# A change to a kernel

A Trainium2 kernel in raw Bass. Each change is traced through the code before it is run; then its result is given, and at the end why.

## The inputs

From the reference program:

~~~python
D_MODEL = 1024
BATCH = 1
SEQ = 128
DEPTH = 2
DEC_BATCH = 1
DEC_SEQ = 512
PAST_LEN = 128
GRID_W = 64
CHUNK = 128
N_EVEN = (DEPTH + 1) // 2
N_ODD = DEPTH // 2
N_SUB = 3
D_FF = 2816
EPS = 1e-6
ROPE_THETA = 10000.0
A_GROUPS = 4
A_DIM = 128
A_WIDTH = A_GROUPS * A_DIM
B_HEADS = 8
B_KV = 2
HEAD_DIM = 64
B_WIDTH = B_HEADS * HEAD_DIM
IN_EVEN = 2 * A_WIDTH + B_WIDTH + 2 * B_KV * HEAD_DIM
MIX_EVEN = A_WIDTH + B_WIDTH
EVEN_SPLITS = (A_WIDTH, 2 * A_WIDTH, 2 * A_WIDTH + B_WIDTH, 2 * A_WIDTH + B_WIDTH + B_KV * HEAD_DIM)
C_HEADS = 4
C_DK = 128
C_DV = 128
C_WIDTH = C_HEADS * C_DV
N_DIR = 2
N_GATES = N_DIR * 2 * C_HEADS
D_GROUPS = 4
D_DIM = 128
D_WIDTH = D_GROUPS * D_DIM
IN_ODD = 2 * C_HEADS * C_DK + 2 * C_WIDTH + N_GATES + D_WIDTH
MIX_ODD = C_WIDTH + D_WIDTH
ODD_SPLITS = (C_HEADS * C_DK, 2 * C_HEADS * C_DK, 2 * C_HEADS * C_DK + C_WIDTH,
              2 * C_HEADS * C_DK + 2 * C_WIDTH, 2 * C_HEADS * C_DK + 2 * C_WIDTH + N_GATES)
~~~

The reference program's inputs, by name, type and shape:

~~~text
x_prompt: float32 [1, 128, 1024]
x_sample: float32 [1, 512, 1024]
c: float32 [1, 1024]
cache_k: float32 [1, 1, 128, 2, 64]
cache_v: float32 [1, 1, 128, 2, 64]
state_C: float32 [1, 1, 2, 4, 128, 128]
state_n: float32 [1, 1, 2, 4, 128]
state_m: float32 [1, 1, 2, 4]
c_ctx: float32 [1024]
norm_gain: float32 [2, 3, 1024]
w_mod: float32 [2, 1024, 9216]
b_mod: float32 [2, 9216]
ffn_w_in: float32 [2, 2, 1024, 5632]
ffn_w_out: float32 [2, 2, 2816, 1024]
w_in_even: float32 [1, 1024, 1792]
w_out_even: float32 [1, 1024, 1024]
spatial_w: float32 [1, 4, 128, 128]
spatial_b: float32 [1, 4, 128]
sgu_gain: float32 [1, 4, 128]
q_gain: float32 [1, 64]
k_gain: float32 [1, 64]
w_in_odd: float32 [1, 1024, 2576]
b_gate_odd: float32 [1, 2, 2, 4]
w_out_odd: float32 [1, 1024, 1024]
~~~

## The kernel

This version passes the check below. Parts that the changes do not touch are left out, as marked.

~~~python
import concourse.bass as bass
from concourse import mybir
from contextlib import ExitStack
import numpy as np
F32 = mybir.dt.float32
F32R = mybir.dt.float32r
ALU = mybir.AluOpType
ACT = mybir.ActivationFunctionType
AX = mybir.AxisListType
P = 128
D = 1024
KT = D // P
# ... lines 13 to 15 left out
TT = T // P
# ... lines 17 to 28 left out
FT = D_FF // P
CHUNKS = (8, 8, 6)
CHUNK_PARTS = 4
DOUBLES = FT // 2
ITEMS = 7
HK = KT // 2
PLAIN_ITEMS = 4
FFN_ITEMS = PLAIN_ITEMS + (DOUBLES - 1) * ITEMS + len(CHUNKS) * KT
# ... lines 37 to 56 left out
def trunk(nc, a, out):
    with ExitStack() as ctx:
# ... lines 59 to 75 left out
        hid_hi = place("hid_hi", [P, CHUNKS[0], T], F32R)
        hid_lo = place("hid_lo", [P, CHUNKS[0], T], F32R)
# ... lines 78 to 104 left out
        HB, HD_AT, WORK = place.at["b_hi"], place.at["hid_hi"], place.at["work"]
# ... lines 106 to 118 left out
        y_rows = place("y_rows", [P, TT, D], at=HB)
# ... lines 120 to 125 left out
        bank = [bank2[i // 2][:, i % 2, :] for i in range(8)]
# ... lines 127 to 138 left out
        x_turned = sem("x_turned")
        x_kept_act = sem("x_kept_act")
# ... lines 141 to 156 left out
        lo_ready = sem("lo_ready")
        w_used = sem("w_used")
# ... lines 159 to 180 left out
        x_updated = sem("x_updated")
# ... lines 182 to 188 left out
        tail_part = sem("tail_part")
        tail_updated = sem("tail_updated")
# ... lines 191 to 195 left out
        stored = sem("stored")
# ... lines 197 to 260 left out
        def early_done(eng, p):
            if p == 7:
                eng.wait_ge(w_used, EU + 8 + 1)
# ... lines 264 to 284 left out
        def tokens_ready(eng, group, t):
            if t == TT - 1:
                eng.wait_ge(w_used, (OU + 5 if group == ODD_VALUES else LAST_UNIT[group]) + 1)
            else:
                eng.wait_ge(tok_ready, (TT - 1) * group + t + 1)
        def u_tile_ready(eng, m):
            if m == 0:
                eng.wait_ge(u_gate_ready, 1)
            else:
                eng.wait_ge(w_used, EU + N_TOK_UNITS + m)
# ... lines 295 to 412 left out
        def odd_tile_ready(eng, f):
# ... lines 414 to 416 left out
            else:
                eng.wait_ge(w_used, OU + unit + 1)
# ... lines 419 to 427 left out
        def chunk_of(d):
            return d // CHUNK_PARTS
        def last_of_chunk(d):
            return d == DOUBLES - 1 or d % CHUNK_PARTS == CHUNK_PARTS - 1
# ... lines 432 to 435 left out
        def doubles_until(c):
            return min(CHUNK_PARTS * (c + 1), DOUBLES)
        def in_ev(f, d, t):
            return FFN_AT[f] + items_before(d) + KT * chunk_of(d) + t
        def out_ev(f, c, u):
            return FFN_AT[f] + items_before(doubles_until(c)) + KT * c + u
        def in_slot(d, t):
            return (items_before(d) + KT * chunk_of(d) + (chunk_of(d) == 2) + t) % RING
        def out_slot(c, u):
            return (items_before(doubles_until(c)) + KT * c + c + u) % RING
        def pairs_before(f, d):
            return 2 * ((DOUBLES - 1) * f + d - 1)
        def part_number(f, d, t):
            return ITEMS * ((DOUBLES - 1) * f + d - 1) + t + 1
        def sums_before(f, d):
            return 4 * ((DOUBLES - 1) * f + d - 1)
# ... lines 452 to 466 left out
        def ffn_tables(f):
            for d in range(DOUBLES):
# ... lines 469 to 476 left out
                if last_of_chunk(d):
                    c = chunk_of(d)
                    for i in range(KT // 2):
                        loads(("out", f, c, i), i % 2, out_ev(f, c, 2 * i + 1))
                    for u in range(KT):
                        takes(out_ev(f, c, u), [out_slot(c, u)])
        def mix_tables(first, units):
            for i in range(units):
                loads(first + i, i % 2, first + i)
                takes(first + i, [i % 2 * 2, i % 2 * 2 + 1])
# ... lines 487 to 539 left out
        def out_base(f):
            return len(CHUNKS) * KT * f + KT * ((f > 0) + (f > 2))
# ... lines 542 to 547 left out
        def scaled(kts, hf):
            tile = scaled_a if kts.start < HK else scaled_b
            first = kts.start % HK + (HK if hf == 0 else 0)
            return tile[:, first:first + kts.stop - kts.start, :]
        TAIL = 2
        def squares_before(n):
            return (KT + TAIL) * (n - 1)
        def kept_squares(n, d, hf):
            return squares_before(n) + d + 1 + (0 if hf == 0 else TAIL)
        KEPT_HALF = (KT, KT + TAIL)
# ... lines 558 to 573 left out
            return tile[:, kts.start % HK:kts.start % HK + kts.stop - kts.start, :]
        def mixed(idx, kt, hf):
            return 2 * KT * idx + KT * hf + kt + 1
        raw_half = [w_raw[:, h * 16 * P:(h + 1) * 16 * P] for h in range(2)]
        def operand(d, t):
            place_of = ((0, 0), (0, 1), (1, 0), (1, 1)) if d == 0 else ((0, 0), (0, 1), (1, 0), (1, 0), (0, 0), (1, 0), (1, 1))
            h, g = place_of[t]
            return raw_half[h].rearrange("p (k g c) -> p k g c", k=HK, g=2)[:, :, g, :]
        def out_operand(c, u):
            n = CHUNKS[c]
            return raw_half[u // 2 % 2][:, 0:n * 2 * P].rearrange("p (n c) -> p n c", c=2 * P)[:, :, u % 2 * P:(u % 2 + 1) * P]
        def ring_in(w, q):
            flat = w[:, :, :, :].rearrange("p s n c -> p (s n c)")
            return flat[:, q * 8 * P:(q + 1) * 8 * P].rearrange("p (k c) -> p k c", c=2 * P)
        def ring_out(w, q, n):
            flat = w[:, :, :, :].rearrange("p s n c -> p (s n c)")
            return flat[:, q * 8 * P:q * 8 * P + n * P].rearrange("p (n c) -> p n c", c=P)
        PAIR_BANKS = ((3, 5, 6), (0, 1, 2))
        def role(d, s, name):
            x0, x1, c = PAIR_BANKS[s]
            return bank["ABC".index(name) == 2 and c or ((x0, x1) if d % 2 == 1 else (x1, x0))["AB".index(name)]][:, 0:HALF]
        ITEM_ROLE = "ACBCAAA"
        ITEM_STARTS = (True, True, True, False, False, False, False)
        TAIL_BANKS = ((0, 1), (3, 2))
# ... lines 598 to 603 stand in the diff
            return bank[Y_BANKS[kt % 2][0]][:, (t - 1) * P:t * P]
        PLAIN_BANKS = (((3, 0), (5, 4)), ((6, 2), (7, 1)))
        B12 = "b12"
        def plain_form(k, hf):
            if hf == 1 and k < HK:
                return b_hi[:, 5, k, :], b_lo[:, 1, k, :]
            t = 0 if k < HK else 2 + hf
            return b_hi[:, t, k % HK, :], b_lo[:, t, k % HK, :]
        MIX_NORMS = (1, 4)
        def mod_col(v, layer, kind, kt):
            return mod[:, v, bass.ds((layer * 3 * N_SUB + kind) * KT + kt, 1)]
        def raw_view(kind, slot):
            if kind == "mix":
                return raw_half[slot].rearrange("p (n c) -> p n c", c=P)
            return raw_half[slot].rearrange("p (n c) -> p n c", c=2 * P)[:, :, 0:P]
        def split_view(w, kind, slot):
            if kind == "one":
                return w[:, slot].rearrange("p (k c) q -> p k c q", c=2)[:, :, 0, :]
            return w[:, slot, :, :]
        @block.sync
        def _(sp):
            w_in = a["ffn_w_in"].rearrange("l h (k p) n -> l h p k n", p=P)
            w_out = a["ffn_w_out"].rearrange("l h (k p) n -> l h p k n", p=P)
            w_mod = a["w_mod"].rearrange("l (k p) n -> l p k n", p=P)
            def raw_free(key):
                if RAW_FREE[key] is not None:
                    sp.wait_ge(lo_ready, RAW_FREE[key] + 1)
# ... lines 631 to 639 left out
            def load_out(f, c, i):
                raw_free(("out", f, c, i))
                l, j = divmod(f, 2)
                k0, n = sum(CHUNKS[:c]), CHUNKS[c]
# ... lines 644 to 669 left out
            def ffn(f):
                for d in range(DOUBLES):
                    last, c = last_of_chunk(d), chunk_of(d)
# ... lines 673 to 692 left out
                    if last and d + 1 < DOUBLES:
# ... lines 694 to 697 left out
                    if last and d + 1 < DOUBLES:
                        load_in(f, d + 1, 1)
                    if d + 1 < DOUBLES:
# ... lines 701 to 714 left out
            def even_sp():
# ... lines 716 to 719 left out
                sp.wait_ge(w_used, in_ev(0, DOUBLES - 1, ITEMS - 1) + 1)
                for i, (c0, n) in enumerate(starts):
# ... lines 722 to 730 left out
                    if i == 2:
                        sp.wait_ge(w_used, EU + 1)
# ... lines 733 to 745 left out
            def odd_sp():
# ... lines 747 to 751 left out
                for i, c0 in enumerate((0, 256, K, K + 256, V, V, DD, DD + 256, O, O + 256)):
# ... lines 753 to 756 left out
                    if i == 1:
                        sp.wait_ge(w_used, OU)
# ... lines 759 to 792 left out
            sp.dma_start(small_rows[KT:2 * KT, 2, :], a["c"].rearrange("b (r p) -> (b r) p", p=P)).then_inc(rows_in, 16)
            sp.dma_start(small_rows[2 * KT:8 * KT, 2, :], a["norm_gain"].rearrange("l s (r p) -> (l s r) p", p=P))\
                .then_inc(rows_in, 16)
            sp.dma_start(small_rows[64:68, 2, :], a["sgu_gain"].rearrange("e g p -> (e g) p")).then_inc(rows_in, 16)
            sp.dma_start(small_rows[68:72, 2, :], a["identity"][0:4, :]).then_inc(rows_in, 16)
            def load_first(r):
                for hf in range(2) if r == 2 else (None,):
                    ks = slice(0, KT) if hf is None else slice(HK * hf, HK * (hf + 1))
                    sp.dma_start(mod_first[r][:, ks, :], w_mod[0][:, ks, r * MOD_COLS:(r + 1) * MOD_COLS])\
                        .then_inc(mod_second_half_in if hf == 1 else mod_first_in[r], 16)
            load_first(0)
            load_first(2)
            load_in(0, 0, 0)
            load_first(1)
            load_in(0, 0, 1)
            load_first(3)
            ffn(0)
            even_sp()
            sp.wait_ge(mix_done, A_GROUPS)
            lead_in(1)
            ffn(1)
            lead_in(2)
            ffn(2)
            odd_sp()
# ... lines 817 to 828 stand in the diff
                for i, (w, v) in enumerate(((0, 0), (0, 1), (1, 0))):
                    for o, cols in outs:
                        ins = pe.matmul(o, w3[w], v3[v][cols], start=first and i == 0, stop=last and i == 2,
                                        skip_group_check=onto_read)
                return ins
            def free_parts(f, d, t):
                done = pairs_before(f, d)
                if t == 0:
                    if d == 1:
                        pe.wait_ge(first_silu, 2 * f + 2)
                    else:
                        pe.wait_ge(c11_done, done)
                elif t == 1:
                    if d == 1:
                        pe.wait_ge(silu_done, 22 * f + 2)
                    else:
                        pe.wait_ge(c12_done, done)
                elif t == 2:
                    pe.wait_ge(prod_done, 22 * f + 2 * d)
                elif t == 3:
                    pe.wait_ge(p5_kept, done + 2)
                elif t == 4:
                    pe.wait_ge(p1_kept, done + 2)
            def free_part(f, d, t, s):
                n = pairs_before(f, d) + s + 1
                if t == 0 and s == 1 and d % CHUNK_PARTS == 0:
                    pe.wait_ge(x_updated, out_base(f) + KT * chunk_of(d))
# ... lines 856 to 866 left out
            def plain_part(f, hf, k, g, s):
                t = 2 * (k // HK) + g
                if hf == 0 and k % HK == 0 and s == 0:
                    pe.wait_ge(lo_ready, in_ev(f, 0, t) + 1)
# ... lines 871 to 882 left out
                if hf == 1 and k % HK == HK - 1 and s == 1:
                    ins.then_inc(w_used, 1)
# ... lines 885 to 911 left out
            def item(f, d, t):
                pe.wait_ge(lo_ready, in_ev(f, d, t) + 1)
# ... lines 914 to 916 left out
                for s in range(2):
# ... lines 918 to 920 left out
                    ins.then_inc(first_part if s == 0 else w_used, 1)
            def out_unit(f, c, u):
                pe.wait_ge(lo_ready, out_ev(f, c, u) + 1)
                pairs = 22 * f + sum(CHUNKS[:c + 1])
# ... lines 925 to 928 left out
                else:
                    pe.wait_ge(x_updated, out_base(f) + KT * c + u - 1)
                n, q = CHUNKS[c], out_slot(c, u)
                for k in range(n):
                    if u == 0 and (k == 0 or k >= n - 2):
                        pe.wait_ge(hid_lo_done, pairs - n + max(k, n - 3) + 1)
                    ins = split_product(
                        [(bank[out_banks(u)[hf]][:, 0:HALF], (slice(None), cols)) for hf, cols in halves()],
                        (ring_out(w_hi, q, n)[:, k, :], ring_out(w_lo, q, n)[:, k, :]), (hid_hi[:, k, :], hid_lo[:, k, :]),
                        k == 0, k == n - 1)
                ins.then_inc(w_used, 1)
# ... lines 940 to 970 left out
            def half_sums(n, hf):
                pe.wait_ge(square_added, half_squares(n, hf))
                for i, (first, _, _) in enumerate(SUM_TILES):
                    t0 = hf * HALF + first
                    ins = pe.matmul(token_sums[hf][:, i:i + 1], ss[:, t0:t0 + P], ones[:, 0:1], start=True, stop=True)
                ins.then_inc(sums_ready, 1)
            def spread_inverse(n, hf):
                pe.wait_ge(inverse_ready, 1 + norms_before(n, hf) + 1)
                for i, (first, r0, r1) in enumerate(SUM_TILES):
                    ins = pe.matmul(inverse_of[hf][:, first + r0:first + r1], rms[r0:r1, hf, i:i + 1].to_broadcast([r1 - r0, P]),
                                    ident[r0:r1, r0:r1], start=True, stop=True)
                ins.then_inc(inverse_spread, 1)
            def out_part(f, c, u, hf, midway=None):
                n, q = CHUNKS[c], out_slot(c, u)
                for k in range(n):
                    if midway is not None and k == 2:
                        midway()
                    ins = split_product([(bank[out_banks(u)[hf]][:, 0:HALF], (slice(None), half_of(hf)))],
                                        (ring_out(w_hi, q, n)[:, k, :], ring_out(w_lo, q, n)[:, k, :]),
                                        (hid_hi[:, k, :], hid_lo[:, k, :]), k == 0, k == n - 1)
                return ins
            def out_tail(f, c, n):
                for u in (KT - 2, KT - 1):
                    pe.wait_ge(lo_ready, out_ev(f, c, u) + 1)
                    pe.wait_ge(x_updated, out_base(f) + KT * c + u - 1)
                    out_part(f, c, u, 0).then_inc(tail_part, 1)
# ... lines 997 to 1009 stand in the diff
                        if f == 0:
                            opening_double(halfway)
                        else:
                            first_double(f, norm_before)
                        continue
                    for t in range(ITEMS):
                        item(f, d, t)
# ... lines 1017 to 1026 stand in the diff
                slot = parity(unit)
                pe.wait_ge(lo_ready, unit + 1)
                for ks in (early, late):
                    for i in range(2):
                        if ks is early and i == 1:
                            banks_free()
                        for k in ks:
                            if ks is late and i == 0:
                                late_ready(k)
                            ins = split_product(
                                [(bank[2 * i + hf][:, 0:HALF], (slice(None), k, cols)) for hf, cols in halves()],
                                (w_hi[:, slot, 2 * k + i, :], w_lo[:, slot, 2 * k + i, :]), (hid_hi, hid_lo),
                                k == early[0], k == late[-1])
                        if ks is late:
                            ins.then_inc(out_ready if i == 0 else w_used, 1)
            def out_pair(unit, ready_x, first):
                slot = parity(unit)
                pe.wait_ge(lo_ready, unit + 1)
                for i in range(2):
                    if ready_x + i >= first + 2:
                        pe.wait_ge(x_updated, ready_x + i - 1)
                    for k in range(KT):
                        ins = split_product(
                            [(bank[2 * i + hf][:, 0:HALF], (slice(None), k, cols)) for hf, cols in halves()],
                            (w_hi[:, slot, 2 * k + i, :], w_lo[:, slot, 2 * k + i, :]), (hid_hi, hid_lo), k == 0, k == KT - 1)
                    ins.then_inc(out_ready if i == 0 else w_used, 1)
            def tail_pair(unit, ready_x, n):
                slot = parity(unit)
                pe.wait_ge(lo_ready, unit + 1)
# ... lines 1056 to 1063 left out
                for i in range(2):
                    pe.wait_ge(x_updated, ready_x + i - 1)
                    part(i, 0).then_inc(tail_part, 1)
                part(0, 1).then_inc(out_ready, 1)
                half_sums(n, 0)
                part(1, 1, lambda: spread_inverse(n, 0)).then_inc(w_used, 1)
            def wide_part(unit, group, t, second):
# ... lines 1071 to 1078 left out
                if t == TT - 1:
                    ins.then_inc(w_used, 1)
                elif second:
                    ins.then_inc(tok_ready, 1)
            def key_part(t, kt):
# ... lines 1084 to 1089 left out
                if kt == KT - 1:
                    ins.then_inc(tok_ready if t < TT - 1 else w_used, 1)
            def fresh_token_units():
                pe.wait_ge(lo_ready, EU + 1)
                for kt in range(KT):
# ... lines 1095 to 1100 left out
                    if kt == 0:
                        pe.wait_ge(x_updated, out_base(1) - KT)
                    key_part(1, kt)
                pe.wait_ge(lo_ready, EU + 1 + 1)
# ... lines 1105 to 1116 left out
            def feature_tile(unit, i, banks, last_sem):
                slot = parity(unit)
                if i == 0:
                    pe.wait_ge(lo_ready, unit + 1)
# ... lines 1121 to 1125 left out
            def even_pe():
                fresh_token_units()
                pe.wait_ge(lo_ready, EU + 2 + 1)
                for t in range(TT):
                    wide_part(EU + 2, EVEN_QUERIES, t, True)
                pe.wait_ge(lo_ready, EU + 3 + 1)
# ... lines 1132 to 1137 left out
                pe.wait_ge(lo_ready, EU + 4 + 1)
# ... lines 1139 to 1152 left out
                for m, (u, i) in enumerate(((5, 0), (5, 1), (6, 0), (7, 0))):
# ... lines 1154 to 1171 left out
                    feature_tile(EU + u, i, 4 + 2 * (m % 2), u_gate_ready if m == 0 else w_used)
# ... lines 1173 to 1227 left out
                def early_part(u, p):
# ... lines 1229 to 1231 left out
                    if p % 8 == 0:
                        pe.wait_ge(lo_ready, unit + 1)
# ... lines 1234 to 1243 left out
                    ins.then_inc(w_used if p == 7 else out_ready, 1)
# ... lines 1245 to 1256 left out
                pe.wait_ge(lo_ready, EU + 10 + 1)
                for i, d in enumerate(LATE):
                    slot = parity(EU + 9) if d >= HK else parity(EU + 10)
                    if i >= 2:
                        pe.wait_ge(x_updated, out_base(1) - KT + i - 1)
# ... lines 1262 to 1266 left out
                    ins.then_inc(w_used if i in LATE_W_USED else out_ready, 1)
                tail_pair(EU + 11, out_base(1) - TAIL, 2)
            def odd_pe():
                def fresh_pairs(unit):
                    for hf, cols in halves():
                        for u in range(2):
                            if hf == 0:
                                pe.wait_ge(lo_ready, unit + u + 1)
                            for kt in range(KT):
# ... lines 1276 to 1281 left out
                                for i in range(2):
# ... lines 1283 to 1286 left out
                                    if hf == 1 and kt == KT - 1:
                                        ins.then_inc(tile_ready if i == 0 else w_used, 1)
                def feature_pair(unit, f0, between=None):
                    for i in range(2):
# ... lines 1291 to 1296 left out
                        feature_tile(unit, i, odd_bank(f), tile_ready if i == 0 else w_used)
# ... lines 1298 to 1322 left out
                pe.wait_ge(lo_ready, OU + 4 + 1)
# ... lines 1324 to 1331 left out
                pe.wait_ge(lo_ready, OU + 5 + 1)
# ... lines 1333 to 1371 left out
                def token_transform(g):
                    def turned_by(t, s, rows, table, first, last):
                        return pe.matmul(quarter_bank(g)[:, rows, :], uv[:, t, g, s * P:(s + 1) * P], table,
                                         start=first, stop=last)
# ... lines 1376 to 1492 left out
                for i in range(1, 3):
                    out_pair(OU + 10 + i, out_base(3) - KT + 2 * i, out_base(3) - KT)
                tail_pair(OU + 13, out_base(3) - TAIL, 5)
            pe.wait_ge(consts_in, 16)
            for n in range(2 * TT):
# ... lines 1498 to 1500 left out
                if n >= 4:
                    pe.wait_ge(x_kept_act if n % 2 == 0 else x_kept_dve, (n - 4) // 2 + 1)
# ... lines 1503 to 1505 left out
                ins.then_inc(x_turned, 1)
# ... lines 1507 to 1531 left out
                                    start=True, stop=True)
                ins.then_inc(first_turned, 1)
            pe.wait_ge(silu_ready, 1)
            pe.wait_ge(pick_ready, 1)
            pe.wait_ge(x_kept_act, TT)
            pe.wait_ge(x_kept_dve, TT)
            mod_rows_of(0, bank[FIRST_SUM_BANK[0]])
            for hf in range(2):
                spread_first(hf)
            turn_first(0)
            mod_rows_of(2, bank[FIRST_SUM_BANK[1]])
            turn_first(1)
            def late_mod(step):
                if step == 0:
                    pe.wait_ge(inverse_kept_in[1], 1)
                    mod_rows_of(1, bank[FIRST_SUM_BANK[2]])
                elif step == 1:
                    turn_first(2)
                    mod_rows_of(3, bank[FIRST_SUM_BANK[3]])
                else:
                    turn_first(3)
            ffn(0, late_mod, None, 1)
            even_pe()
            ffn(1, None, 2, 3)
# ... lines 1556 to 1563 stand in the diff
                if REUSE[ev] > 0:
                    act.wait_ge(w_used, REUSE[ev])
            def split_hi(unit, kind):
                act.wait_ge(raw_in[parity(unit)], RAW_COUNT[unit])
                ring_free(unit)
                act.activation(split_view(w_hi, kind, parity(unit)), raw_view(kind, parity(unit)), ACT.Copy).then_inc(hi_ready, 1)
            def item_hi(f, d, t):
                if d == 0:
                    act.wait_ge(raw_in[t // 2], RAW_COUNT["in", f, d, t // 2])
                elif t in (0, 2):
                    act.wait_ge(raw_in[t // 2], RAW_COUNT["in", f, d, t // 2])
                elif t < 6:
                    act.wait_ge(sums_done, sums_before(f, d) + {1: 1, 3: 3, 4: 3, 5: 4}[t])
                ring_free(in_ev(f, d, t))
                act.activation(ring_in(w_hi, in_slot(d, t)), operand(d, t), ACT.Copy).then_inc(hi_ready, 1)
            def out_hi(f, c, u):
                act.wait_ge(raw_in[u // 2 % 2], RAW_COUNT["out", f, c, u // 2])
                ring_free(out_ev(f, c, u))
                act.activation(ring_out(w_hi, out_slot(c, u), CHUNKS[c]), out_operand(c, u), ACT.Copy).then_inc(hi_ready, 1)
            def square(n, i, c, d):
                if i >= 2:
                    act.wait_ge(square_added, squares_before(n) + i - 1)
                act.activation(squares[:, c, :], x[:, d, :], ACT.Square).then_inc(squared, 1)
            def square_half(n, d, hf, x_before):
                if hf == 0:
                    act.wait_ge(tail_updated, TAIL * (n - 1) + d - (KT - TAIL) + 1)
                else:
                    act.wait_ge(x_updated, x_before + d + 1)
# ... lines 1592 to 1599 left out
            def keep_inverse_of(n, hf):
                act.wait_ge(inverse_spread, 2 * n + hf + 1)
                act.activation(ss[:, half_of(hf)], inverse_of[hf], ACT.Copy).then_inc(inverse_kept_in[hf], 1)
# ... lines 1603 to 1625 left out
            def mix_norm(n, unit, x_before):
# ... lines 1627 to 1629 left out
                def rounded(kt, hf):
                    shifted_whole(n, kt, hf)
                    act.activation(h_hi[:, kt, half_of(hf)], scaled(slice(kt, kt + 1), hf)[:, 0, :], ACT.Copy).then_inc(h_hi_ready, 1)
# ... lines 1633 to 1654 left out
            def form_high(n, f, kt, hf):
# ... lines 1656 to 1660 left out
                if kt >= HK:
                    act.activation(b_hi[:, 2 + hf, kt - HK:kt - HK + 1, :], view, ACT.Copy).then_inc(form_hi[2 + hf], 1)
                elif hf == 0:
                    act.activation(b_hi[:, 0, kts, :], view, ACT.Copy).then_inc(form_hi[0], 1)
                else:
                    act.activation(b_hi[:, 5, kts, :], view, ACT.Copy).then_inc(form12_hi, 1)
            def sum_forms(f):
# ... lines 1668 to 1672 left out
                act.activation(b_hi[:, 1, :, :], t1[:, :, :], ACT.Copy).then_inc(form_hi[1], 1)
                act.wait_ge(sums_of_forms_ready, 4 * f + 2)
                act.activation(b_hi[:, 4, :, :], t2[:, :, :], ACT.Copy).then_inc(form_hi[4], 1)
# ... lines 1676 to 1679 left out
                act.wait_ge(w_used, in_ev(f, 0, 2) + 1)
# ... lines 1681 to 1685 left out
                act.wait_ge(w_used, in_ev(f, 0, 1) + 1)
                act.activation(b_hi[:, 5, :, :], z12_[:, :, :], ACT.Copy).then_inc(form_hi[5], 1)
                item_hi(f, 1, 3)
            def last_form(f):
                act.wait_ge(sums_of_forms_ready, 4 * f + 4)
                act.activation(b_hi[:, 6, :, :], quadrants(f)[1][:, :, :], ACT.Copy).then_inc(form_hi[6], 1)
# ... lines 1692 to 1721 left out
            def keep_hidden(f, d, s):
                k = 2 * d - sum(CHUNKS[:chunk_of(d)])
                act.wait_ge(prod_done, 22 * f + 2 * d + s + 1)
                act.activation(hid_hi[:, k + s, :], work[:, s, 0:2, :].rearrange("p a b -> p (a b)"), ACT.Copy)\
                    .then_inc(hid_hi_done, 1)
            def part_done(f, d, t, s):
                if s == 0:
                    act.wait_ge(first_part, part_number(f, d, t))
                else:
                    act.wait_ge(w_used, in_ev(f, d, t) + 1)
            def keep_p1(f, d, s):
# ... lines 1733 to 1735 left out
                act.activation(work[:, s, 0, :], role(d, s, "A"), ACT.Copy).then_inc(p1_kept, 1)
            def keep_p5(f, d, s):
# ... lines 1738 to 1740 left out
                act.activation(work[:, s, 2, :], role(d, s, "C"), ACT.Copy).then_inc(p5_kept, 1)
            def keep_u2(f, d, s):
# ... lines 1743 to 1745 left out
                act.activation(work[:, s, 1, :], role(d, s, "A"), ACT.Copy).then_inc(u2_kept, 1)
            def double(f, d):
                last = last_of_chunk(d)
                c = chunk_of(d)
# ... lines 1750 to 1784 left out
            def ffn(f, after):
                for d in range(1, DOUBLES):
                    double(f, d)
                    if not last_of_chunk(d):
                        continue
                    c = chunk_of(d)
                    for u in range(KT):
                        if u < HK:
                            out_hi(f, c, HK + u)
                        elif d + 1 < DOUBLES:
# ... lines 1795 to 1800 left out
                        if d + 1 == DOUBLES and after[0] is not None and u < KT - TAIL:
                            act.wait_ge(x_updated, out_base(f) + KT * c + u + 1)
                            square(after[0], u, u % 2, u)
                x_before = out_base(f) + KT * (len(CHUNKS) - 1)
# ... lines 1805 to 1808 left out
            def mix_squares(n, f, base, unit):
                for d in range(KT - TAIL):
                    if d % 2 == 0 and d >= 2:
                        split_hi(unit + d // 2 + 1, "mix")
                    act.wait_ge(x_updated, base + d + 1)
# ... lines 1814 to 1817 left out
            def even_act():
# ... lines 1819 to 1849 left out
                act.activation(spatial_t[:, :, :], bank[0][:, :].rearrange("p (g q) -> p g q", g=A_GROUPS), ACT.Copy)\
# ... lines 1851 to 1856 left out
                def keep_spatial(g):
                    act.wait_ge(spatial_gated, g + 1)
                    act.activation(hid_hi[:, g, :], u_gate[:, g, :], ACT.Copy).then_inc(spatial_hi, 1)
                def keep_turn(n):
                    act.wait_ge(turned, n + 1)
                    turned_out(lambda dst, src: act.activation(dst, src, ACT.Copy, scale=1.0 if n < 4 else -HD ** -0.5), n)\
# ... lines 1863 to 1873 left out
                def keep_turned(i):
# ... lines 1875 to 1877 left out
                    act.activation(prob_t[:, i % PROBS, 0:n], bank2[2][:, :, :].rearrange("p a b -> p (a b)")[:, 0:n],
                                   ACT.Copy).then_inc(prob_kept, 1)
# ... lines 1880 to 1889 left out
                for u in range(PAIRS + 2):
# ... lines 1891 to 1899 left out
                    if u >= 2 and (u - 2) % (NH // 2) == NH // 2 - 1:
                        t = (u - 2) // (NH // 2)
                        act.wait_ge(att_ready, t + 1)
                        act.activation(hid_hi[:, 4:8, t * P:(t + 1) * P],
                                       bank[6 + t % 2][:, :].rearrange("p (k t) -> p k t", k=4), ACT.Copy).then_inc(att_hi, 1)
                base = out_base(1) - KT
                for i, d in enumerate(LATE):
                    if i == 2:
                        split(11)
                    act.wait_ge(x_updated, base + i + 1)
# ... lines 1910 to 1913 left out
            def odd_act():
                def keep(f):
                    odd_tile_ready(act, f)
                    dst, func = (q_f, ACT.Copy) if f < 4 else (o_f, ACT.Sigmoid)
# ... lines 1918 to 1923 left out
                act.activation(gate_parts[:, :, 0:16], gate_raw[:, :, :], ACT.Copy).then_inc(gate_w_hi, 1)
# ... lines 1925 to 1930 left out
                for hf, cols in halves():
                    ins = act.activation(gate_rows[:, cols], bank[hf][0:32, 0:HALF], ACT.Copy)
# ... lines 1933 to 1945 left out
                for n in range(0, UV, 2):
                    act.wait_ge(uv_ready, n + 1)
                    act.activation(uv[:, n // 2, 0:2, :], bank[n % 4][:, :].rearrange("p (g c) -> p g c", g=2), ACT.Copy)\
                        .then_inc(uv_kept_act, 1)
                for n in range(0, K_TURNS, 2):
                    act.wait_ge(k_turned, n + 1)
                    src = bank[(UV + n) % 4][:, :]
                    if n < TT:
                        act.activation(k_t[:, n, :], src, ACT.Copy).then_inc(k_kept_act, 1)
                    else:
                        act.activation(state[:, n - TT, :, 0:P], src.rearrange("p (h k) -> p h k", h=CH), ACT.Copy)\
                            .then_inc(k_kept_act, 1)
                split(11)
                def token_high(g):
                    act.wait_ge(four_ready, g + 1 if g == 0 else g + 2)
                    act.activation(by_quarter(hid_hi[:, 4 + g, T_CTX:T]), quarter_bank(g), ACT.Copy,
# ... lines 1962 to 1976 left out
                def values(n):
                    if n in STATE_GROUPS:
# ... lines 1979 to 1982 left out
                        for h in range(CH):
                            ins = act.activation(v_w[:, c, h, :], v_one[:, t, h, :], ACT.Copy,
# ... lines 1985 to 1988 left out
                act.activation(hid_hi[:, 4:8, 0:T_CTX], bank[3][:, :].rearrange("p (g t) -> p g t", g=D_GROUPS), ACT.Copy,
# ... lines 1990 to 2005 left out
                for h in range(CH):
                    act.activation(hid_hi[:, h, :], o_f[:, h, :], ACT.Copy).then_inc(c_hi, 1)
                mix_squares(5, 3, out_base(3) - KT, OU + 10)
            for t in range(TT):
                n = 2 * t
                act.wait_ge(x_turned, n + 1)
                act.activation(x[:, 0:4, t * P:(t + 1) * P],
                               bank[n % 4][:, :].rearrange("p (k t) -> p k t", k=4), ACT.Copy).then_inc(x_kept_act, 1)
                act.wait_ge(x_in[(t + 1) // 2], 16)
                if t >= 1:
                    act.wait_ge(sums_ready, t)
                act.activation(squares[:, :, :].rearrange("p a b -> p (a b)")[:, 0:D], x_rows[:, t, :], ACT.Square,
                               accum_out=x_rms[:, t:t + 1]).then_inc(sums_ready, 1)
            act.wait_ge(rows_kept, 1)
            given = rows_t[:, 0:2 * KT].rearrange("p (v k) -> p v k", v=2)
            act.wait_ge(wide_cleared, 1)
            act.activation(wide_c[:, :, 0:2].rearrange("p k v -> p v k"), given, ACT.Silu).then_inc(silu_ready, 1)
            def keep_rows(n):
                act.wait_ge(mod_first_sum, n + 1)
                if n >= 2:
                    act.wait_ge(first_turned, n - 1)
                act.activation(mod_rows[:, n % 2, :], bank[FIRST_SUM_BANK[n]][:, :], ACT.Copy).then_inc(mod_rows_ready, 1)
            act.wait_ge(sums_ready, TT)
            act.activation(x_rms[:, :], x_rms[:, :], ACT.Sqrt, scale=1.0 / D, bias=eps[:, 0:1]).then_inc(rms_ready, 1)
            keep_rows(0)
            for hf in range(2):
                keep_inverse_of(0, hf)
            keep_rows(1)
            opening_norm(keep_rows)
            ffn(0, (1, "mix"))
            even_act()
            ffn(1, (norm_at[2], "in"))
# ... lines 2038 to 2048 stand in the diff
            def split_lo(unit, kind):
                dve.wait_ge(hi_ready, unit + 1)
                dve.tensor_tensor(split_view(w_lo, kind, parity(unit)), raw_view(kind, parity(unit)),
                                  split_view(w_hi, kind, parity(unit)).bitcast(F32), ALU.subtract).then_inc(lo_ready, 1)
            def split_lo_part(unit, part):
                dve.wait_ge(hi_ready, unit + 1)
                ks = slice(part * KT, (part + 1) * KT)
                low, raw, high = (view[:, ks] for view in (split_view(w_lo, "mix", parity(unit)), raw_view("mix", parity(unit)),
                                                           split_view(w_hi, "mix", parity(unit)).bitcast(F32)))
                ins = dve.tensor_tensor(low, raw, high, ALU.subtract)
                if part == 1:
                    ins.then_inc(lo_ready, 1)
            def item_lo(f, d, t):
                dve.wait_ge(hi_ready, in_ev(f, d, t) + 1)
                q = in_slot(d, t)
                dve.tensor_tensor(ring_in(w_lo, q), operand(d, t), ring_in(w_hi, q).bitcast(F32), ALU.subtract).then_inc(lo_ready, 1)
            def out_lo(f, c, u):
                dve.wait_ge(hi_ready, out_ev(f, c, u) + 1)
                q, n = out_slot(c, u), CHUNKS[c]
                dve.tensor_tensor(ring_out(w_lo, q, n), out_operand(c, u), ring_out(w_hi, q, n).bitcast(F32), ALU.subtract)\
                    .then_inc(lo_ready, 1)
            def weight_sum(f, d, i):
                n = sums_before(f, d) + i
# ... lines 2072 to 2075 left out
                else:
                    dve.wait_ge(sums_done, n)
                    dve.wait_ge(lo_ready, in_ev(f, d, (0, 2, 3)[i - 1]) + 1)
# ... lines 2079 to 2081 left out
            def add_pieces(layer, j, d, banks, hfs):
                for hf, v, cols, in_bank in PIECES:
                    if hf in hfs:
                        xs = x[:, d, cols]
                        ins = dve.scalar_tensor_tensor(out=xs, in0=bank[banks[hf]][:, in_bank],
                                                       scalar=mod_col(v, layer, 3 * j + 2, d), in1=xs,
                                                       op0=ALU.mult, op1=ALU.add)
                return ins
            def update_x(unit, layer, j, d, banks):
                if unit is not None:
                    dve.wait_ge(w_used, unit + 1)
                add_pieces(layer, j, d, banks, (0, 1)).then_inc(x_updated, 1)
            def update_first_half(n, layer, j, d, banks):
                dve.wait_ge(tail_part, TAIL * (n - 1) + d - (KT - TAIL) + 1)
                add_pieces(layer, j, d, banks, (0,)).then_inc(tail_updated, 1)
# ... lines 2097 to 2125 left out
            def add_grains(kind, first, n):
                for i in range(first, first + n):
# ... lines 2128 to 2222 left out
            def sum_forms(n, f):
# ... lines 2224 to 2238 left out
                dve.wait_ge(w_used, in_ev(f, 0, 1) + 1)
# ... lines 2240 to 2249 left out
                dve.wait_ge(w_used, in_ev(f, 0, 3) + 1)
# ... lines 2251 to 2309 left out
            def low_hidden(f, d, s):
                k, n = 2 * d - sum(CHUNKS[:chunk_of(d)]), 22 * f + 2 * d
# ... lines 2312 to 2315 left out
            def part_done(f, d, t, s):
                if s == 0:
                    dve.wait_ge(first_part, part_number(f, d, t))
                else:
                    dve.wait_ge(w_used, in_ev(f, d, t) + 1)
# ... lines 2321 to 2334 left out
            def double(f, d):
                last = last_of_chunk(d)
                c = chunk_of(d)
# ... lines 2338 to 2386 left out
                if last and c == len(CHUNKS) - 1:
# ... lines 2388 to 2393 left out
                    out_lo(f, c, 2)
                    out_lo(f, c, 3)
                else:
                    weight_sum(f, d + 1, 3)
            def lead_step(f, d, u):
                if u == 5:
                    weight_sum(f, d, 0)
                item_lo(f, d, u - HK)
                if u == 5:
                    weight_sum(f, d, 1)
                elif u == 6:
                    weight_sum(f, d, 2)
                elif u == 7 and d > 0:
                    weight_sum(f, d, 3)
            def ffn(f, after, fills=lambda: None):
                l, h = divmod(f, 2)
                for d in range(1, DOUBLES):
                    double(f, d)
                    if not last_of_chunk(d):
                        continue
                    c = chunk_of(d)
                    final = d + 1 == DOUBLES
                    tail = final and after[0] is not None
                    added = ADDED[f].get(c)
# ... lines 2418 to 2423 stand in the diff
                        elif not final:
                            lead_step(f, d + 1, u)
                        elif after[1] == "mix":
                            if u == 5:
                                split_lo(FFN_AT[f] + FFN_ITEMS, "mix")
                        elif after[1] == "in":
                            if u == HK:
                                item_lo(f + 1, 0, 0)
                        if added is not None and u + 1 < KT:
                            add_grains(added, sum(ADD_OPS[:u + 1]), ADD_OPS[u + 1])
                        if tail:
                            add_sq(after[0], u, u % 2)
                if after[0] is None:
                    return
                for u in (KT - 2, KT - 1):
                    update_first_half(after[0], l, 2 * h, u, out_banks(u))
                def last_half(u):
                    dve.wait_ge(w_used, out_ev(f, len(CHUNKS) - 1, u) + 1)
                    add_pieces(l, 2 * h, u, out_banks(u), (1,)).then_inc(x_updated, 1)
                if after[1] == "mix":
                    mix_norm(after[0], FFN_AT[f] + FFN_ITEMS + 1, last_half, fills)
                else:
                    norm_by_half(after[0], f + 1, last_half, lambda: item_lo(f + 1, 0, 1))
            def do(ins):
                chain.inc(ins)
                chain.wait()
            def mix_updates(n, layer, unit, f):
                for d in range(KT - TAIL):
# ... lines 2452 to 2461 left out
                for i in range(TAIL):
                    update_first_half(n, layer, 1, KT - TAIL + i, TAIL_BANKS[i])
                def last_half(d):
                    if d == KT - TAIL:
                        dve.wait_ge(out_ready, EVEN_OUT + 4)
                    else:
                        dve.wait_ge(w_used, unit + 3 + 1)
                    add_pieces(layer, 1, d, TAIL_BANKS[d - (KT - TAIL)], (1,)).then_inc(x_updated, 1)
# ... lines 2470 to 2482 left out
            def even_dve():
# ... lines 2484 to 2600 left out
                for u in range(PAIRS + 3):
# ... lines 2602 to 2605 left out
                    if u - 1 in EARLY_OF:
                        p = EARLY_OF[u - 1]
                        early_done(dve, p)
                        add_pieces(0, 1, p // 2, (early_bank(u - 1),) * 2, (p % 2,)).then_inc(early_added, 1)
# ... lines 2610 to 2615 left out
                for i, d in enumerate(LATE):
                    if i == 2:
                        split(11)
                    if i in LATE_W_USED:
                        dve.wait_ge(w_used, LATE_W_USED[i] + 1)
                    else:
                        dve.wait_ge(out_ready, LATE_READY[i])
                    add_pieces(0, 1, d, late_banks(i), (0, 1)).then_inc(x_updated, 1)
# ... lines 2624 to 2626 left out
                for i in range(TAIL):
                    update_first_half(2, 0, 1, KT - TAIL + i, TAIL_BANKS[i])
                def last_half(d):
                    if d == KT - TAIL:
                        dve.wait_ge(out_ready, EVEN_OUT)
                    else:
                        dve.wait_ge(w_used, EU + 11 + 1)
                    add_pieces(0, 1, d, TAIL_BANKS[d - (KT - TAIL)], (1,)).then_inc(x_updated, 1)
# ... lines 2635 to 2858 left out
            for n in range(1, 2 * TT, 2):
                dve.wait_ge(x_turned, n + 1)
# ... lines 2861 to 2907 left out
    after = (k[:, None] > k[None, :]).astype(np.float32)
# ... lines 2909 to 2915 left out
_OUTS = [("y_prompt", (1, T_CTX, D)), ("y_sample", (1, T_LAT, D)),
# ... lines 2917 to 2930 left out
~~~

## The check

Each version is built for the chip and then run in the instruction-level simulator with its race detector on. The run must end, and the outputs must be finite and agree with the reference within bounds. A version can fail by a data race, a semaphore race, a deadlock, NaN or inf, wrong values, a read of memory that it has not written, or a refusal by the build. The simulator fills memory that was never written with NaN and refuses most reads of bytes that still belong to an earlier tile.

## Change 1, to the kernel above

~~~diff
--- before.py
+++ after.py
@@ -598,6 +598,8 @@
         def out_banks(u):
             return (2, 7) if u % 2 == 0 else (0, 1)
         Y_BANKS = ((4, 3), (5, 6))
+        LAST_COLS = slice((KT - 1) * P, KT * P)
+        NORMS = 5
         def y_block(kt, t):
             if t == 0:
                 return bank[Y_BANKS[kt % 2][1]][:, 0:P]
@@ -817,12 +819,14 @@
             lead_in(3)
             ffn(3)
             y_sample = out["y_sample"][0].rearrange("(t p) d -> p t d", p=P)
-            for first, end in ((0, HK), (HK, KT - 1), (KT - 1, KT)):
+            for first, end in ((0, HK), (HK, KT - 2), (KT - 2, KT - 1)):
                 sp.wait_ge(x_kept_act, TT + end)
                 cols = slice(first * P, end * P)
                 sp.dma_start(y_sample[:, :, cols], y_rows[:, 1:TT, cols]).then_inc(stored, 16)
                 sp.dma_start(out["y_prompt"][0][:, cols], y_rows[:, 0, cols]).then_inc(stored, 16)
-            sp.wait_ge(stored, 16 * 6)
+            sp.wait_ge(x_kept_act, TT + KT + 1)
+            sp.dma_start(y_sample[:, :, LAST_COLS], y_rows[:, 1:TT, LAST_COLS]).then_inc(stored, 16)
+            sp.wait_ge(stored, 16 * 8)
         @block.tensor
         def _(pe):
             def split_product(outs, w3, v3, first, last, onto_read=False):
@@ -997,13 +1001,24 @@
                 out_part(f, c, KT - 2, 1).then_inc(w_used, 1)
                 half_sums(n, 0)
                 out_part(f, c, KT - 1, 1, lambda: spread_inverse(n, 0)).then_inc(w_used, 1)
-            def turn_out(kt):
-                pe.wait_ge(x_updated, out_base(3) + (len(CHUNKS) - 1) * KT + kt + 1)
-                if kt >= 2:
+            def turn_out(kt, tiles=range(TT)):
+                if tiles.stop < TT:
+                    pe.wait_ge(tail_updated, TAIL * NORMS + 1)
+                else:
+                    pe.wait_ge(x_updated, out_base(3) + (len(CHUNKS) - 1) * KT + kt + 1)
+                if kt >= 2 and tiles.start == 0:
                     pe.wait_ge(x_kept_act, TT + kt - 1)
-                for t in range(TT):
+                for t in tiles:
                     ins = pe.transpose(y_block(kt, t), x[:, kt, t * P:(t + 1) * P], ident[:, :])
                 ins.then_inc(x_turned, 1)
+            def last_out_unit(f, c, u):
+                pe.wait_ge(lo_ready, out_ev(f, c, u) + 1)
+                pe.wait_ge(x_updated, out_base(f) + KT * c + u - 1)
+                out_part(f, c, u, 0).then_inc(tail_part, 1)
+                turn_out(u - 1)
+                out_part(f, c, u, 1).then_inc(w_used, 1)
+                turn_out(u, range(2))
+                turn_out(u, range(2, TT))
             def ffn(f, halfway=None, norm_before=None, norm_after=None):
                 for d in range(DOUBLES):
                     if d == 0:
@@ -1017,10 +1032,13 @@
                         mod_step(f, d, t)
                     if last_of_chunk(d):
                         tail = d == DOUBLES - 1 and norm_after is not None
-                        for u in range(KT - TAIL if tail else KT):
+                        final = f == 3 and d == DOUBLES - 1
+                        for u in range(KT - TAIL if tail else KT - 1 if final else KT):
                             out_unit(f, chunk_of(d), u)
-                            if f == 3 and d == DOUBLES - 1 and u >= 2:
-                                turn_out(u - 2)
+                            if final and u >= 1:
+                                turn_out(u - 1)
+                        if final:
+                            last_out_unit(f, chunk_of(d), KT - 1)
                         if tail:
                             out_tail(f, chunk_of(d), norm_after)
             def first_out_pair(unit, early, late, banks_free, late_ready):
@@ -1556,8 +1574,6 @@
             ffn(2, None, 3, 4)
             odd_pe()
             ffn(3, None, 5)
-            turn_out(KT - 2)
-            turn_out(KT - 1)
         @block.scalar
         def _(act):
             def ring_free(ev):
@@ -2038,11 +2054,19 @@
             ffn(2, (norm_at[2] + 1, "mix"))
             odd_act()
             ffn(3, (None, None))
-            for kt in range(KT):
+            for kt in range(KT - 1):
                 act.wait_ge(x_turned, 2 * TT + kt + 1)
                 cols = slice(kt * P, (kt + 1) * P)
                 act.activation(y_rows[:, 1:TT, cols], bank[Y_BANKS[kt % 2][0]][:, :].rearrange("p (t c) -> p t c", c=P), ACT.Copy)
                 act.activation(y_rows[:, 0, cols], y_block(kt, 0), ACT.Copy).then_inc(x_kept_act, 1)
+            act.wait_ge(x_turned, 2 * TT + KT)
+            act.activation(y_rows[:, 0, LAST_COLS], y_block(KT - 1, 0), ACT.Copy)
+            act.activation(y_rows[:, 1, LAST_COLS], y_block(KT - 1, 1), ACT.Copy).then_inc(x_kept_act, 1)
+            act.wait_ge(x_kept_act, TT + KT)
+            act.dma_start(out["y_prompt"][0][:, LAST_COLS], y_rows[:, 0, LAST_COLS]).then_inc(stored, 16)
+            act.wait_ge(x_turned, 2 * TT + KT + 1)
+            late_tokens = bank[Y_BANKS[(KT - 1) % 2][0]][:, P:4 * P].rearrange("p (t c) -> p t c", c=P)
+            act.activation(y_rows[:, 2:TT, LAST_COLS], late_tokens, ACT.Copy).then_inc(x_kept_act, 1)
         @block.vector
         def _(dve):
             chain = Count(dve, dve_chain)
@@ -2418,6 +2442,12 @@
                     if added is not None:
                         add_grains(added, 0, ADD_OPS[0])
                     for u in range(KT - TAIL if tail else KT):
+                        if final and not tail and u == KT - 1:
+                            dve.wait_ge(tail_part, TAIL * NORMS + 1)
+                            add_pieces(l, 2 * h, u, out_banks(u), (0,)).then_inc(tail_updated, 1)
+                            dve.wait_ge(w_used, out_ev(f, c, u) + 1)
+                            add_pieces(l, 2 * h, u, out_banks(u), (1,)).then_inc(x_updated, 1)
+                            continue
                         update_x(out_ev(f, c, u), l, 2 * h, u, out_banks(u))
                         if u < HK:
                             out_lo(f, c, HK + u)
~~~

### Trace

1. The diff, hunk by hunk.
 - Names: `LAST_COLS` = columns 896 to 1024, `NORMS = 5`.
 - Sync tail: the store loop now ends at block 6. A wait on `x_kept_act` and a `y_sample` store of the last block follow, and `stored` is awaited at 16 * 8.
 - `turn_out` takes `tiles`, and waits on `tail_updated` when the range stops early.
 - `last_out_unit` is new: `out_part` per half, `tail_part`, `w_used`, and two partial turns of block 7.
 - PE `ffn`: the final chunk runs units 0 to 6, turning block u-1 after unit u, then `last_out_unit`.
 - The two trailing `turn_out` calls are removed.
 - ACT tail: blocks 0 to 6 as before. Block 7 is kept in two stages, with a `y_prompt` DMA on the ACT queue.
 - DVE `ffn`: unit 7 of the final chunk is updated by halves.

2. Sizes. The token axis is 128 + 512 = 640, consistent with `y_rows[:, 1:TT]` feeding the 512-token `y_sample`, so TT = 5 and a half is 320 tokens. Tiles 0 and 1 are tokens 0 to 255, inside the first half. Tile 2 is tokens 256 to 383 and needs both halves. `range(2)` after the first half and `range(2, TT)` after the second cover all five tiles.

3. Are the counts 11 right for `tail_part` and `tail_updated`? Tails with norms are n = 1 (ffn 0), 2 (even mix), 3 (ffn 1), 4 (ffn 2) and 5 (odd mix). Each does two `tail_part` increments, and `update_first_half` increments `tail_updated` twice, giving 10 of each. `last_out_unit` gives `tail_part` 11, which meets `dve.wait_ge(tail_part, TAIL * NORMS + 1)`. DVE then raises `tail_updated` to 11, the value PE awaits. The ffn 3 call has `after[0]` None, so no other increment comes between.

4. Deadlock check on unit 7, with `out_base(3)` = 72 + 16 = 88 and the last chunk starting at 104. PE waits for `x_updated` 110: units 0 to 5 updated, so unit 5's banks 0 and 1 are free. It writes bank 0, then increments `tail_part`. `turn_out(6)` wants `x_updated` 111, which is unit 6 and depends only on that unit's earlier `w_used`. PE then writes bank 1 and increments `w_used` once, as `out_unit` would. DVE adds bank 0 while PE may write bank 1: different banks. Its second-half wait `out_ev(f, c, u) + 1` is met by that single increment. The `continue` skips nothing needed at u = 7: `out_lo` runs only for u < 4, and `add_grains` needs u + 1 < 8. No cycle appears.

5. Earlier turns. After unit 1 PE turns block 0, and so on to block 5 after unit 6. Y banks are (4, 3) for even blocks and (5, 6) for odd ones; output banks are (2, 7) and (0, 1), so they are disjoint. Block 6 waits `x_kept_act` 5 + 5 = 10, meaning blocks 0 to 4 are kept, so banks 4 and 3 are free. Block 7's first call waits 11: block 5 is out of banks 5 and 6. The second call skips this wait, but those banks belong to block 7 by then.

6. The `x_turned` counts. 10 from the opening and 7 from blocks 0 to 6 make 17. `range(2)` gives 18 = 2 * TT + KT, the first ACT wait. `range(2, TT)` gives 19, the second. Both agree.

7. Stores. `x_kept_act` is 12 after block 6, 13 after ACT keeps tile 1, and 14 after the late tokens. The loop's last store waits for 5 + 7 = 12. ACT waits for its own 13 before its `y_prompt` DMA, whose source was written by the preceding ACT activation on the in-order queue. Sync waits for 14 before reading tiles 1 to 4. `stored` receives six increments in the loop, one from ACT and one more from sync: 8 * 16 = 128. Only the full total is awaited, so the mixed queues do no harm.

8. x itself: does the early transpose read bytes that DVE is changing? The first call reads tokens 0 to 255 of block 7, while DVE's second half writes tokens 320 to 639. These are disjoint. Tile 2 waits for `x_updated` 112.

9. Block 7's PSUM. `y_block(7, 0)` is bank 6. `y_block(7, t)` for t = 1 to 4 is bank 5 at columns (t-1)*128. So tile 1 is bank 5 columns 0 to 127, and tiles 2 to 4 are bank 5 columns 128 to 511. ACT, after `x_turned` 18, runs `act.activation(y_rows[:, 1, LAST_COLS], y_block(KT - 1, 1), ACT.Copy)`, a read of bank 5. PE then runs `turn_out(u, range(2, TT))`, writing bank 5. Does anything hold PE until ACT has finished with tile 1?

10. The second call's only wait is `x_updated` 112. `kt >= 2 and tiles.start == 0` is false at start 2, so no `x_kept_act` wait is made. DVE reaches 112 through `w_used` and its own adds; it has no wait on ACT. `w_used` was raised before the first two transposes were issued. No chain leads from ACT's `x_kept_act` 13 to PE's tiles 2 to 4.

11. Do they meet in time? DVE's second half starts while PE is transposing tiles 0 and 1, so `x_updated` 112 can come about when those finish. ACT starts then with bank 6 and reads bank 5 next, while PE writes bank 5. The overlap is likely, not merely allowed. Columns are disjoint, so no bytes clash. But the Trainium skill's PSUM page says a TensorE write and a ScalarE read of one bank and quadrant at the same time collide even at disjoint columns, and that the hardware does not arbitrate. All 128 partitions are used on both sides, so all quadrants are shared.

12. ACT's later read, `late_tokens`, follows `x_turned` 19 and PE's last write there, so it is ordered. Bank 6 is not written again.

13. Weighed up: counts, stores and the unit-7 handshake close. The unordered bank-5 pair stays open, PE writing tiles 2 to 4 against ACT reading tile 1. Any transposed values would still be right by bytes, so the forecast rests on the bank conflict being reported as a race.

Verdict before the run: it fails with a data race (chance of passing: 20 in 100).

### Result

The version failed with a data race.

~~~text
PsumBankConflict: PSUM bank conflict (core 0): PE WRITE(banks4_5) and the earlier Activation READ(banks4_5) both use PSUM bank 5, partitions 0-31, and nothing orders them: the earlier instruction is Activation instruction #1405 and engine PE is only synchronized with Activation instructions through #1401.
Prior Instruction I-21345 : ACT Activation out=[dt.float32@y_rows_92_set+1920:[[5120, 128], [1, 128]]] in=[dt.float32@banks4_5_set+512:[[1024, 128], [1, 128]], 0, 1, 0] func=ActivationFunctionType.Copy  update:S[x_kept_act]++1
Current Instruction I-17863 :  PE Matmult wait:S[x_updated]>=112 out=[dt.float32@banks4_5_set+640:[[1024, 128], [1, 128]]] in=[dt.float32@ident_71_set:[[128, 128], [1, 128]], dt.float32@x_49_set+4736:[[5120, 128], [1, 128]]] start_tensor_calc=True stop_tensor_calc=True is_transpose=True tile_size=(128, 128) tile_position=(0, 0) 
~~~

## Trying a fix

Steps 9 to 11 found it: Activation #1405, reading `banks4_5_set+512` with `x_kept_act` ++1, is tile 1's keep; I-17863, writing +640 behind only `x_updated` >= 112, is tile 2's transpose. Both use bank 5. PE needs `x_kept_act` 13, the count that keep raises, before tiles 2 to 4.

~~~diff
--- before.py
+++ after.py
@@ -1019,4 +1019,5 @@
                 out_part(f, c, u, 1).then_inc(w_used, 1)
                 turn_out(u, range(2))
+                pe.wait_ge(x_kept_act, TT + u + 1)
                 turn_out(u, range(2, TT))
             def ffn(f, halfway=None, norm_before=None, norm_after=None):
~~~

With u = 7 the wait is for 13, raised by ACT's tile 1 keep after `x_turned` 18, which PE has already issued, so no cycle forms. The next increment, to 14, follows `x_turned` 19 and hence this wait. Banks 5 and 6 are then ordered throughout block 7. The remaining risk is a fault hidden behind the first one, perhaps in the new ACT store or the final counts; both recount correctly. Chance of passing: 90 in 100.

The patched version passed the check.

The pass confirms that awaiting `x_kept_act` 13 orders PE's tiles 2 to 4 after ACT's tile 1 read, and that no second fault stops the check; the patched version was not run on a chip. It cures the fault. The early keep, the ACT store and the update by halves stay. Given up is any overlap of the late transposes with ACT's copies of tiles 0 and 1.

## Why change 1 failed

The deciding rule, in the message and the Trainium skill's PSUM page, is bank by quadrant, whatever the columns. That page gives `PSUM_COLLISION` and mostly wrong reader data for overlapping accesses, so a chip is exposed if they overlap; that timing is not run. Before change 1 all five transposes of a block came in one call, and ACT read only after the last.

The trace in hindsight. The forecast was right. Steps 9 and 10 decided it: ACT's tile 1 read and PE's tiles 2 to 4 share bank 5, and `x_updated` 112 brings no order with that read.

Step 13 is false in "Any transposed values would still be right by bytes": by the Trainium skill's PSUM page ACT's colliding read mostly returns wrong data, so tile 1 in `y_rows` could be wrong.

Step 10 overstates "raised before the first two transposes were issued": the code only places the matmul carrying `w_used` ahead of them, and the increment comes on completion.

Step 11's "likely" overlap is a guess about timing. Step 2's half of 320 rests on left-out lines; the message's x row of 5120 = 8 * 640 supports the 640 tokens that it halves.

The counts 11, 18, 19 and 128 recount correctly, and the patched version, which passed, leaves them unchanged.

To carry over. When one PSUM evacuation is split into an early and a late stage, check that the late TensorE writes use another bank, or other 32-partition quadrants of it, than the early ScalarE or VectorE reads, or wait for them; disjoint columns of one bank and quadrant are not enough.
